# Schedule of the early expert-weight loads in the sync stream, and the split of the first layer norm's squares between Pool and PE

A Trainium2 kernel in raw Bass, reviewed for correctness before it was run.

## The reference

~~~python
import math
import jax, jax.numpy as jnp
from jax import lax
import numpy as np
D_MODEL = 1024
BATCH = 1
SEQ = 256
DEPTH = 1
DEC_BATCH = 8
DEC_SEQ = 1
PAST_LEN = 2048
PAGE_SIZE = 128
D_CONV = D_MODEL
CONV_W = 3
D_SSM = D_MODEL
SSM_H = 16
SSM_GROUPS = D_SSM // SSM_H
STATE_N = 64
DT_MIN = 0.001
DT_MAX = 0.1
N_EXPERTS = 64
TOP_K = 8
N_ROUTE_GROUPS = 8
TOPK_GROUPS = 4
D_EXPERT = 256
D_SHARED = 256
ROUTED_SCALE = 2.5
LN_EPS = 1e-5
ALPHA = (2.0 * DEPTH) ** 0.25
BETA = (8.0 * DEPTH) ** -0.25
D_IN = 3 * D_CONV + D_SSM + 2 * D_MODEL
kernel_name = "hybrid_shortconv_s5_moe_decode_step"
F32 = jnp.float32
def layer_norm(x, g, b):
    xf = x.astype(F32)
    mu = jnp.mean(xf, axis=-1, keepdims=True)
    var = jnp.mean(jnp.square(xf - mu), axis=-1, keepdims=True)
    y = (xf - mu) * lax.rsqrt(var + LN_EPS) * g.astype(F32) + b.astype(F32)
    return y.astype(x.dtype)
def short_conv(u, prev, w):
    L = u.shape[1]
    full = jnp.concatenate([prev.astype(u.dtype), u], axis=1)
    y = full[:, 0:L] * w[0]
    for k in range(1, CONV_W):
        y = y + full[:, k:k + L] * w[k]
    return y, full[:, L:]
def ssm_discretize(a_re, a_im, log_dt):
    dt = jnp.exp(log_dt.astype(F32))[:, None]
    ar = a_re.astype(F32)
    ai = a_im.astype(F32)
    mag = jnp.exp(ar * dt)
    lr = mag * jnp.cos(ai * dt)
    li = mag * jnp.sin(ai * dt)
    den = ar * ar + ai * ai
    fr = ((lr - 1.0) * ar + li * ai) / den
    fi = (li * ar - (lr - 1.0) * ai) / den
    return lr, li, fr, fi
def ssm_combine(e1, e2):
    a1r, a1i, b1r, b1i = e1
    a2r, a2i, b2r, b2i = e2
    return (a2r * a1r - a2i * a1i,
            a2r * a1i + a2i * a1r,
            a2r * b1r - a2i * b1i + b2r,
            a2r * b1i + a2i * b1r + b2i)
def ssm_branch(u, h0r, h0i, a_re, a_im, log_dt, b_re, b_im, c_re, c_im, d_skip):
    bsz, L, _ = u.shape
    uf = u.astype(F32)
    ug = uf.reshape(bsz, L, SSM_GROUPS, SSM_H)
    lr, li, fr, fi = ssm_discretize(a_re, a_im, log_dt)
    br = b_re.astype(F32)
    bi = b_im.astype(F32)
    bbr = fr[..., None] * br - fi[..., None] * bi
    bbi = fr[..., None] * bi + fi[..., None] * br
    xr = jnp.einsum('blgh,gnh->blgn', ug, bbr)
    xi = jnp.einsum('blgh,gnh->blgn', ug, bbi)
    h0r = h0r.astype(F32)
    h0i = h0i.astype(F32)
    xr = xr.at[:, 0].add(lr * h0r - li * h0i)
    xi = xi.at[:, 0].add(lr * h0i + li * h0r)
    ar = jnp.broadcast_to(lr, (1, L) + lr.shape)
    ai = jnp.broadcast_to(li, (1, L) + li.shape)
    _, _, hr, hi = lax.associative_scan(ssm_combine, (ar, ai, xr, xi), axis=1)
    y = (jnp.einsum('blgn,ghn->blgh', hr, c_re.astype(F32))
         - jnp.einsum('blgn,ghn->blgh', hi, c_im.astype(F32)))
    y = y.reshape(bsz, L, D_SSM) + d_skip.astype(F32) * uf
    return y, hr[:, -1], hi[:, -1]
def moe_ffn(x, w_router, router_bias, w_gate, w_up, w_down, ws_gate, ws_up, ws_down):
    bsz, L, D = x.shape
    t = x.reshape(-1, D)
    scores = jax.nn.sigmoid(t.astype(F32) @ w_router.astype(F32))
    biased = scores + router_bias.astype(F32)
    grp = biased.reshape(-1, N_ROUTE_GROUPS, N_EXPERTS // N_ROUTE_GROUPS)
    grp_score = jnp.sum(lax.top_k(grp, 2)[0], axis=-1)
    _, gidx = lax.top_k(grp_score, TOPK_GROUPS)
    gmask = jnp.sum(jax.nn.one_hot(gidx, N_ROUTE_GROUPS, dtype=F32), axis=-2)
    emask = jnp.repeat(gmask, N_EXPERTS // N_ROUTE_GROUPS, axis=-1)
    _, eidx = lax.top_k(jnp.where(emask > 0, biased, -jnp.inf), TOP_K)
    w = jnp.take_along_axis(scores, eidx, axis=-1)
    w = w / jnp.sum(w, axis=-1, keepdims=True) * ROUTED_SCALE
    comb = jnp.sum(jax.nn.one_hot(eidx, N_EXPERTS, dtype=F32) * w[..., None], axis=-2)
    h = jax.nn.silu(jnp.einsum('td,edf->tef', t, w_gate)) * jnp.einsum('td,edf->tef', t, w_up)
    routed = jnp.einsum('tef,efd->td', h * comb[..., None].astype(h.dtype), w_down)
    shared = (jax.nn.silu(t @ ws_gate) * (t @ ws_up)) @ ws_down
    return (routed + shared).reshape(bsz, L, D)
def hybrid_layer(x, conv_prev, h0r, h0i, p):
    split_at = [D_CONV, 2 * D_CONV, 3 * D_CONV, 3 * D_CONV + D_SSM, 3 * D_CONV + D_SSM + D_MODEL]
    proj = x @ p['w_in'] + p['b_in']
    bg, cg, xc, us, ga, gb = jnp.split(proj, split_at, axis=-1)
    conv_out, conv_new = short_conv(cg * xc, conv_prev, p['conv_w'])
    ya = (bg * conv_out) @ p['w_conv_out']
    ys, hr, hi = ssm_branch(us, h0r, h0i, p['a_re'], p['a_im'], p['log_dt'],
                            p['ssm_b_re'], p['ssm_b_im'], p['ssm_c_re'], p['ssm_c_im'], p['ssm_d'])
    z = jax.nn.gelu(ys).astype(x.dtype)
    glu = z * jax.nn.sigmoid(z @ p['w_glu'] + p['b_glu'])
    yb = glu @ p['w_ssm_out']
    m = jax.nn.sigmoid(ga) * ya + jax.nn.sigmoid(gb) * yb
    x = layer_norm(ALPHA * x + m @ p['w_o'], p['ln1_g'], p['ln1_b'])
    f = moe_ffn(x, p['w_router'], p['router_bias'], p['w_gate'], p['w_up'], p['w_down'],
                p['ws_gate'], p['ws_up'], p['ws_down'])
    x = layer_norm(ALPHA * x + f, p['ln2_g'], p['ln2_b'])
    return x, conv_new, hr, hi
def run_trunk(x, conv_st, re_st, im_st, params):
    convs, res, ims = [], [], []
    for l in range(DEPTH):
        p = {k: v[l] for k, v in params.items()}
        x, c, r, i = hybrid_layer(x, conv_st[l], re_st[l], im_st[l], p)
        convs.append(c)
        res.append(r)
        ims.append(i)
    return x, jnp.stack(convs), jnp.stack(res), jnp.stack(ims)
def setup_inputs(seed: int = 0) -> dict:
    key = jax.random.key(seed)
    ks = jax.random.split(key, 33)
    nrm = lambda k, s, sc: jax.random.normal(k, s, F32) * sc
    L_ = DEPTH
    n_idx = jnp.arange(STATE_N, dtype=F32)
    return {
        'x_prompt': nrm(ks[0], (BATCH, SEQ, D_MODEL), 1.0),
        'x_sample': nrm(ks[1], (DEC_BATCH, DEC_SEQ, D_MODEL), 1.0),
        'state_conv': nrm(ks[2], (L_, DEC_BATCH, CONV_W - 1, D_CONV), 0.5),
        'state_ssm_re': nrm(ks[3], (L_, DEC_BATCH, SSM_GROUPS, STATE_N), 0.5),
        'state_ssm_im': nrm(ks[4], (L_, DEC_BATCH, SSM_GROUPS, STATE_N), 0.5),
        'w_in': nrm(ks[5], (L_, D_MODEL, D_IN), D_MODEL ** -0.5),
        'b_in': nrm(ks[6], (L_, D_IN), 0.02),
        'conv_w': nrm(ks[7], (L_, CONV_W, D_CONV), CONV_W ** -0.5),
        'w_conv_out': nrm(ks[8], (L_, D_CONV, D_MODEL), D_CONV ** -0.5),
        'a_re': -0.5 * jnp.exp(nrm(ks[9], (L_, SSM_GROUPS, STATE_N), 0.01)),
        'a_im': math.pi * n_idx + nrm(ks[10], (L_, SSM_GROUPS, STATE_N), 0.01),
        'log_dt': jax.random.uniform(ks[11], (L_, SSM_GROUPS), F32, math.log(DT_MIN), math.log(DT_MAX)),
        'ssm_b_re': nrm(ks[12], (L_, SSM_GROUPS, STATE_N, SSM_H), (2.0 * SSM_H) ** -0.5),
        'ssm_b_im': nrm(ks[13], (L_, SSM_GROUPS, STATE_N, SSM_H), (2.0 * SSM_H) ** -0.5),
        'ssm_c_re': nrm(ks[14], (L_, SSM_GROUPS, SSM_H, STATE_N), STATE_N ** -0.5),
        'ssm_c_im': nrm(ks[15], (L_, SSM_GROUPS, SSM_H, STATE_N), STATE_N ** -0.5),
        'ssm_d': nrm(ks[16], (L_, D_SSM), 1.0),
        'w_glu': nrm(ks[17], (L_, D_SSM, D_SSM), D_SSM ** -0.5),
        'b_glu': nrm(ks[18], (L_, D_SSM), 0.02),
        'w_ssm_out': nrm(ks[19], (L_, D_SSM, D_MODEL), D_SSM ** -0.5),
        'w_o': nrm(ks[20], (L_, D_MODEL, D_MODEL), BETA * D_MODEL ** -0.5),
        'ln1_g': 1.0 + nrm(ks[21], (L_, D_MODEL), 0.02),
        'ln1_b': nrm(ks[22], (L_, D_MODEL), 0.02),
        'w_router': nrm(ks[23], (L_, D_MODEL, N_EXPERTS), D_MODEL ** -0.5),
        'router_bias': nrm(ks[24], (L_, N_EXPERTS), 0.01),
        'w_gate': nrm(ks[25], (L_, N_EXPERTS, D_MODEL, D_EXPERT), D_MODEL ** -0.5),
        'w_up': nrm(ks[26], (L_, N_EXPERTS, D_MODEL, D_EXPERT), D_MODEL ** -0.5),
        'w_down': nrm(ks[27], (L_, N_EXPERTS, D_EXPERT, D_MODEL), BETA * D_EXPERT ** -0.5),
        'ws_gate': nrm(ks[28], (L_, D_MODEL, D_SHARED), D_MODEL ** -0.5),
        'ws_up': nrm(ks[29], (L_, D_MODEL, D_SHARED), D_MODEL ** -0.5),
        'ws_down': nrm(ks[30], (L_, D_SHARED, D_MODEL), BETA * D_SHARED ** -0.5),
        'ln2_g': 1.0 + nrm(ks[31], (L_, D_MODEL), 0.02),
        'ln2_b': nrm(ks[32], (L_, D_MODEL), 0.02),
    }
def reference(x_prompt, x_sample, state_conv, state_ssm_re, state_ssm_im,
              w_in, b_in, conv_w, w_conv_out, a_re, a_im, log_dt,
              ssm_b_re, ssm_b_im, ssm_c_re, ssm_c_im, ssm_d, w_glu, b_glu, w_ssm_out, w_o,
              ln1_g, ln1_b, w_router, router_bias, w_gate, w_up, w_down,
              ws_gate, ws_up, ws_down, ln2_g, ln2_b):
    params = {
        'w_in': w_in, 'b_in': b_in, 'conv_w': conv_w, 'w_conv_out': w_conv_out,
        'a_re': a_re, 'a_im': a_im, 'log_dt': log_dt,
        'ssm_b_re': ssm_b_re, 'ssm_b_im': ssm_b_im, 'ssm_c_re': ssm_c_re, 'ssm_c_im': ssm_c_im,
        'ssm_d': ssm_d, 'w_glu': w_glu, 'b_glu': b_glu, 'w_ssm_out': w_ssm_out, 'w_o': w_o,
        'ln1_g': ln1_g, 'ln1_b': ln1_b, 'w_router': w_router, 'router_bias': router_bias,
        'w_gate': w_gate, 'w_up': w_up, 'w_down': w_down,
        'ws_gate': ws_gate, 'ws_up': ws_up, 'ws_down': ws_down,
        'ln2_g': ln2_g, 'ln2_b': ln2_b,
    }
    bsz = x_prompt.shape[0]
    zero_conv = jnp.zeros((DEPTH, bsz, CONV_W - 1, D_CONV), x_prompt.dtype)
    zero_ssm = jnp.zeros((DEPTH, bsz, SSM_GROUPS, STATE_N), F32)
    y_prompt, conv_p, re_p, im_p = run_trunk(x_prompt, zero_conv, zero_ssm, zero_ssm, params)
    y_sample, conv_s, re_s, im_s = run_trunk(x_sample, state_conv, state_ssm_re, state_ssm_im, params)
    return (y_prompt, y_sample, conv_p, re_p, im_p, conv_s, re_s, im_s)
_drawn_inputs = setup_inputs
def setup_inputs(seed=0):
    import zlib
    import numpy as np
    out = dict(_drawn_inputs(seed))
    spreads = {}
    factors = {'a_re': 8.0, 'b_glu': 7.341, 'ln2_g': 2.892, 'ln2_b': 2.741}
    for name, (base, spread) in spreads.items():
        noise = np.random.default_rng([zlib.crc32(name.encode()), seed]).standard_normal(out[name].shape)
        drawn = base * np.exp(spread * noise) if base else spread * noise
        out[name] = __import__('jax').numpy.asarray(drawn.astype(out[name].dtype))
    for name, factor in factors.items():
        out[name] = (out[name] * factor).astype(out[name].dtype)
    return out
~~~

## The kernel before

This version passed the check below.

Parts that the change does not touch are left out, as marked.

~~~python
from contextlib import ExitStack
import numpy as np
import concourse.bass as bass
from concourse import mybir
ALU = mybir.AluOpType
ACT = mybir.ActivationFunctionType
AX = mybir.AxisListType
F32 = mybir.dt.float32
I32 = mybir.dt.int32
BF16 = mybir.dt.bfloat16
P = 128
D = 1024
KC = D // P
LP = 256
NS = 8
T = LP + NS
G, H, N = 64, 16, 64
NT = G * N // P
PB = P // 32
SEG = 64
NSEG = LP // SEG
SS = NS // NSEG
ROW = SEG + SS
HC = KC // 2
E = 64
F = 256
FC = F // P
TOPK, RG, TOPG = 8, 8, 4
EG = E // RG
ROUTED_SCALE = 2.5
EPS = 1e-5
ALPHA = 2.0 ** 0.25
TC = 3
US, CG, XC, BG, GA, GB, CONV, GLU, SSM, OUT = (i * KC for i in range(10))
STRIPS = 10 * KC
RING = 4
UNIT = 2
UNITS = NT // UNIT
TURN_AT = 6
X_FROM = CG + 4
Y_AFTER = [41, 43, 45, 47, 49, 51, 53, 55]
GELU_AFTER = [47, 47, 47, 48, 50, 52, 54, 55]
X_PARTS = 4
V_BIN = 0
V_BGLU = V_BIN + 6 * KC
V_CW = V_BGLU + KC
V_D = V_CW + 3 * KC
V_LN = V_D + KC
V_ARE = V_LN + 4 * KC
V_AIM = V_ARE + NT
V_LDT = V_AIM + NT
V_RB = V_LDT + NT
NV = V_RB + E
EXP_C = [1.0 / 5040, 1.0 / 720, 1.0 / 120, 1.0 / 24, 1.0 / 6, 0.5, 1.0, 1.0]
LN2_HI, LN2_LO = 0.693359375, -2.12194440e-4
PI2_A, PI2_B, PI2_C = 6.28125, 1.9350051879882812e-03, 3.0199159819567e-07
MAGIC = 12582912.0
GONE = -1e30
# ... lines 59 to 67 left out
def build(nc, x_t, w_front, vecs, b_sm, c_sm, h0, conv_state, w_router, w_gu, w_dn,
          o_y, o_conv_p, o_conv_s, o_ssm_p, o_ssm_s):
    with ExitStack() as ctx:
        def sb(name, shape, dt=F32):
            return ctx.enter_context(nc.sbuf_tensor(name, shape, dt))
        def sem(name):
            return ctx.enter_context(nc.semaphore(name))
        def carve(flat, *shapes):
            at, out = 0, []
            for shape in shapes:
                n = int(np.prod(shape))
                names = "abcd"[:len(shape)]
                v = flat[:, at:at + n].rearrange(f"p ({' '.join(names)}) -> p {' '.join(names)}", **{m: k for m, k in zip(names, shape)})
                out.append(v)
                at += n
            assert at <= flat.shape[1], (at, flat.shape)
            return out
        SL = 64
        SLOTS = 4
        PAIRS = E // 2
        BIG = float(1 << 20)
        GU_BANK = 0
        SUM_BANKS = (1, 7, 4, 5)
        SUMS = len(SUM_BANKS)
        MEAN_BANK, SQUARE_BANK = (4, 2), (5, 6)
        SHARED_BANKS = (7, 4, 5, 1)
        TOTAL_BANK = 3
        LAST_BANKS = (3, 6, 1, 7, 0, 5, 4, 3)
        vec = sb("vec", [P, NV])
        ident = sb("ident", [P, P])
        ones = sb("ones", [P, P])
        tri = sb("tri", [P, P])
        tri16 = sb("tri16", [P, P], BF16)
        ones16 = sb("ones16", [P, P], BF16)
        mu = sb("mu", [P, 3, T])
        sml = sb("sml", [P, 24, NT])
        cst = sb("cst", [P, KC, 2, NS])
        rounds = sb("rounds", [P, 2], I32)
        idx = sb("idx", [P, 2], mybir.dt.uint32)
        xT = sb("xT", [P, KC, T])
        us = sb("us", [P, KC, T])
        cgb = sb("cgb", [P, KC, T])
        xcb = sb("xcb", [P, KC, T])
        bgb = sb("bgb", [P, KC, T])
        ring = sb("ring", [P, RING, KC, P])
        low = sb("low", [P, 6 * D])
        high = sb("high", [P, 2 * NT * T + 4096 + 2 * NT * SEG + NT * ROW + 2 * NT * 32 + 2 * NT * NS])
        b_in_sm, bb, bT = carve(low[:], (2, NT, 32), (2, NT, 32), (2, KC, P))
        prod_odd, = carve(low[:], (2, 4, UNIT * LP))
        gab, gbb = carve(low[:], (KC, T), (KC, T))
        xt, prod, cosT, sinT, decay, cS, h0s = carve(
            high[:], (2, NSEG, NT, ROW), (2, 4, UNIT * LP), (NT, SEG), (NT, SEG), (NT, ROW), (2, NT, 32), (2, NT, NS))
        x_rows, xg, dn_6, y_flat = carve(low[:], (D,), (KC, P), (FC, D), (2 * D,))
        y_terms, = carve(y_flat.bitcast(BF16)[:, 0:3 * D], (3, D))
        _, hT = carve(sml[:].rearrange("p a t -> p (a t)"), (64,), (FC, T))
        sil, wts = carve(mu[:].rearrange("p a t -> p (a t)"), (FC, T), (TC, E))
        hT_sl, h_sl, sil_sl = carve(mu[:].rearrange("p a t -> p (a t)"), (FC, 2 * SL), (F,), (F,))
        gu_ring, dn_ring, y_rest, _, gu_4 = carve(high[:], (SLOTS, KC, 2 * F), (SLOTS, FC, D), (D,), (64,), (KC, 2 * F))
        wr = y_rest[:, 0:KC * E].rearrange("p (k e) -> p k e", k=KC)
        xrow = [y_flat[:, 0:D], y_flat[:, D:2 * D], y_rest]
        scores, rt = carve(xg.rearrange("p k s -> p (k s)"), (TC, E), (4, TC, E))
        top8, cmp, before, scores_t = carve(x_rows, (TC, RG, 8), (TC, RG, RG), (RG, RG), (2 * P,))
        gu_5, = carve(ring[:].rearrange("p s k m -> p (s k m)"), (KC, 2 * F))
        dn_4, = carve(bgb[:].rearrange("p k t -> p (k t)"), (FC, D))
        dn_5, = carve(us[:].rearrange("p k t -> p (k t)"), (FC, D))
        dn_7, = carve(xcb[:].rearrange("p k t -> p (k t)"), (FC, D))
        SLOT_PAIRS = ((4, 5), (0, 1), (2, 3))
        DOWN_PAIRS = ((4, 5), (0, 1), (2, 3), (7, 5), (0, 1), (2, 3))
        gu = [gu_ring[:, i] for i in range(SLOTS)] + [gu_4, gu_5]
        dn = [dn_ring[:, i] for i in range(SLOTS)] + [dn_4, dn_5, dn_6, dn_7]
        val_flat, pos, s_flat, iota, pk_flat, small, group, token_no, sw_flat = carve(
            xT[:].rearrange("p k t -> p (k t)"), (TC * E * 3,), (TC, E), (2 * TC * SL,), (2, SL), (TC * E // 2,), (64,), (3, TC, RG), (T,), (T,))
        val, = carve(val_flat.bitcast(BF16), (TC, E, 2, 3))
        S, = carve(s_flat.bitcast(BF16), (2, TC, 2 * SL))
        sw, = carve(sw_flat.bitcast(BF16), (2, T))
        pk, = carve(pk_flat.bitcast(BF16), (TC, E))
        wr_g = y_flat[:, D:D + KC * E].rearrange("p (k e) -> p k e", k=KC)
        HT = T - P
        logits_t = y_flat[:, D + KC * E:D + KC * E + HT]
        sw_last, channel_sum, sw_sums = carve(xT[:].rearrange("p k t -> p (k t)"), (T,), (T,), (2, T))
        meta, dest, gain, row_sum = carve(sml[:].rearrange("p a t -> p (a t)"), (2, 2), (2, 1), (2, 1), (2, 1))
        r_, x1, sq = xcb[:], cgb[:], us[:]
        acc = x1
        POOL_SQUARES = 6
        strip_sums, weight_sum = (sml[:].rearrange("p a t -> p (a t)")[:, a:b] for a, b in ((0, KC * KC), (2 * NT, 2 * NT + KC)))
        tok = [P, P, NS]
        x_dram = nc.dram_tensor("x_rows_dram", [T, D], F32, kind="Internal").ap()
        tokid = small[:, 0:TC]
        router_bias = sml[:, 23, 0:1]
        psum = ctx.enter_context(nc.psum_tensor("banks", [P, 8, 512], F32))
        Y_BANK = (4, 5)
        X_BANKS = (psum[:, 0:2], psum[:, 2:4], psum[:, 4:6])
        scores_in = psum[:].rearrange("p b f -> p (b f)")[:, 6 * 512 - E:6 * 512 - E + TC * E].rearrange("p (c e) -> p c e", c=TC)
        s_vec, s_b, s_c, s_h0, s_cst = (sem(n) for n in ("vec_loaded", "b_loaded", "c_loaded", "h0_loaded", "cst_loaded"))
        slot_loaded = [sem(f"slot{i}_loaded") for i in range(RING)]
        x_in = [sem(f"x_part{i}_loaded") for i in range(X_PARTS)]
        second_strip = [sem(f"second_strip_half{h}_loaded") for h in range(2)]
        strips_done = sem("strips_done")
        bank_free = [sem(f"bank{i}_free") for i in range(2)]
        ident_ready = sem("ident_ready")
        before_ready = sem("before_ready")
        tri_ready = sem("tri_ready")
        acc_ready = sem("acc_ready")
        weights_ready = sem("weights_ready")
        weights_out = sem("weights_out")
        weights_read = sem("weights_read")
        scores_cleared = sem("scores_cleared")
        pool_own = sem("pool_own")
        dve_own = sem("dve_own")
        angles_ready = sem("angles_ready")
        sines_ready = sem("sines_ready")
        bb_ready = sem("bb_ready")
        bt_turned = sem("bt_turned")
        bt_ready = sem("bt_ready")
        negc_ready = sem("negc_ready")
        bx_ready = sem("bx_ready")
        bx_used = sem("bx_used")
        demod_done = sem("demod_done")
        xt_made = sem("xt_made")
        rot_done = sem("rot_done")
        scanned = sem("scanned")
        fin_ready = sem("final_states_ready")
        y_ready_ssm = sem("ssm_out_ready")
        y_used = sem("ssm_out_used")
        z_ready = sem("z_ready")
        v_ready = sem("v_ready")
        u_ready = sem("u_ready")
        glu_ready = sem("glu_ready")
        m_ready = sem("m_ready")
        conv_stored = sem("conv_stored")
        ssm_stored = sem("ssm_stored")
        centered = sem("centered")
        squared = sem("squared")
        stat_out = sem("stat_out")
        weights_summed = sem("out_weights_summed")
        mean_parts = sem("first_mean_parts_ready")
        squares_summed = sem("first_squares_summed")
        constants_ready = sem("router_constants_ready")
        var_ready = sem("var_ready")
        std_ready = sem("std_ready")
        x1_ready = sem("x1_ready")
        logits_ready = sem("logits_ready")
        scores_ready = sem("scores_ready")
        gained = sem("router_gained")
        bias_out = sem("router_bias_out")
        bias_ready = sem("router_bias_ready")
        logits_scaled = sem("logits_scaled")
        scores_turned = sem("scores_turned")
        x1_scaled = sem("x1_scaled")
        y_scaled = sem("y_scaled")
        router_loaded = sem("router_loaded")
        xrow_turned = sem("xrow_turned")
        xrow_ready = sem("xrow_ready")
        rows_stored = sem("rows_stored")
        picks_ready = sem("picks_ready")
        counted = sem("counted")
        lists_ready = sem("lists_ready")
        iotas_ready = sem("iotas_ready")
        gathers_cleared = sem("gathers_cleared")
        shared_gu = sem("shared_gu")
        shared_mid = sem("shared_gu_first_halves")
        shared_silu = sem("shared_silu")
        shared_h = sem("shared_h")
        shared_dn = sem("shared_dn")
        shared_used = sem("shared_used")
        gu_in = [[sem(f"gu_slot{i}_half{h}_loaded") for h in range(2)] for i in range(6)]
        dn_in = [sem(f"dn_slot{i}_loaded") for i in range(8)]
        dve_idx = sem("dve_idx")
        shifted = sem("positions_shifted")
        select_ready = sem("select_ready")
        selected = sem("selected")
        idx_ready = sem("idx_ready")
        gathered = [sem(f"gathered{i}") for i in range(2)]
        turned = sem("turned")
        xg_ready = sem("xg_ready")
        gu_mid = sem("gu_first_half_done")
        gu_done = sem("gu_done")
        silu_done = sem("silu_done")
        hx_ready = sem("hx_ready")
        dn_done = sem("dn_done")
        gain_ready = sem("gain_ready")
        first_term = sem("first_term_ready")
        rest_ready = sem("rest_ready")
        second_term = sem("second_term_ready")
        y_split = sem("y_split")
        last_dn = sem("last_dn_half_done")
        last_rows = sem("last_rows_ready")
        shared_first = sem("shared_first_chunk_done")
        shared_added = sem("shared_first_chunk_added")
        channels_summed = sem("channels_summed")
        rows_summed = sem("rows_summed")
        rows_moved = sem("rows_moved")
        h_turned = sem("h_turned")
        hT_ready = sem("hT_ready")
        numbers_ready = sem("token_numbers_ready")
        sw_ready = sem("sw_ready")
        combined = sem("combined")
        added = sem("added")
        y_ready = sem("y_ready")
        stored = sem("stored")
        def over_segments(table, k):
            return table[:, UNIT * k:UNIT * k + UNIT].rearrange("p (o t) s -> p o t s", o=1).broadcast_to([P, NSEG, UNIT, SEG])
        def by_segments(ap):
            return ap.rearrange("p t (g s) -> p g t s", s=SEG)
        def half_prod(k, i):
            return (prod, prod_odd)[k // 2 % 2][:, k % 2, i].rearrange("p (g t s) -> p g t s", t=UNIT, s=SEG)
        def sine_product(c, u, r):
            return prod[:, c % 2, 2 * u + r].rearrange("p (g t s) -> p g t s", t=UNIT, s=SEG)
        def prompt_part(r, k):
            return xt[:, r, :, UNIT * k:UNIT * k + UNIT, 0:SEG]
        def samples(ap):
            return ap.rearrange("p t (g i) -> p g t i", i=SS)
        def strip_count(n):
            return 16 * (n // RING + (0 if n % RING < 2 else 1))
        with nc.Block() as block:
            PER_TURN = 6
            TURNS = (PAIRS - 2) // PER_TURN
            MORE = (6, 5, 5, 6)
            MOST = TURNS + sum(MORE)
            assert 2 + PER_TURN * TURNS == PAIRS and len(MORE) == T // SL
            def n_turns(eng):
                eng.wait_ge(lists_ready, 1)
                return eng.value_load(rounds[0:1, 0:1], min_val=TURNS, max_val=MOST)
            HALVES = [slice(D // 2 * h, D // 2 * (h + 1)) for h in range(2)]
            @block.sync
            def _(sp):
                for i in range(X_PARTS):
                    part = slice(KC // X_PARTS * i, KC // X_PARTS * (i + 1))
                    sp.dma_start(xT[:, part], x_t[:, part]).then_inc(x_in[i], 16)
                    sp.dma_start(ring[:, 0, part], w_front[0, :, P * part.start:P * part.stop]).then_inc(x_in[i], 16)
                    if i == 0:
                        sp.dma_start(vec[:], vecs).then_inc(s_vec, 16)
                for h in range(2):
                    sp.dma_start(ring[:, 1, HC * h:HC * h + HC], w_front[1, :, P * HC * h:P * HC * (h + 1)]).then_inc(second_strip[h], 16)
                sp.dma_start(ring[:, 2], w_front[2]).then_inc(slot_loaded[2], 16)
                sp.dma_start(b_in_sm, b_sm).then_inc(s_b, 16)
                sp.dma_start(ring[:, 3], w_front[3]).then_inc(slot_loaded[3], 16)
                sp.dma_start(h0s, h0).then_inc(s_h0, 16)
                sp.dma_start(cst[:], conv_state).then_inc(s_cst, 16)
                sp.dma_start(cS, c_sm).then_inc(s_c, 16)
                def load_gu(s, w, halves=range(2)):
                    for h in halves:
                        sp.dma_start(gu[s][:, HC * h:HC * h + HC], w[:, HC * 2 * F * h:HC * 2 * F * (h + 1)]).then_inc(gu_in[s][h], 16)
                parts = [("gu", 2, 0), ("dn", 2, 0), ("gu", 3, 1), ("dn", 3, 1), ("gu", 0, 4), ("dn", 4, 2), ("gu", 4, 2), ("dn", 5, 3), ("gu", E, 3), ("dn", E, 6)]
                for n in range(RING, STRIPS):
                    sp.wait_ge(strips_done, n - RING + 1)
                    if n - RING >= OUT:
                        sp.wait_ge(weights_summed, n - RING - OUT + 1)
                    sp.dma_start(ring[:, n % RING], w_front[n]).then_inc(slot_loaded[n % RING], 16)
                    if n == CONV + RING:
                        sp.wait_ge(u_ready, 1)
                        sp.dma_start(o_conv_p, cgb[:, :, LP - 2:LP]).then_inc(conv_stored, 16)
                        sp.dma_start(o_conv_s[:, :, 0], cst[:, :, 1]).then_inc(conv_stored, 16)
                        sp.dma_start(o_conv_s[:, :, 1], cgb[:, :, LP:T]).then_inc(conv_stored, 16)
                    if n == GLU + 2:
                        sp.wait_ge(fin_ready, 4)
                        sp.dma_start(o_ssm_p, sml[:, 18:20]).then_inc(ssm_stored, 16)
                        sp.dma_start(o_ssm_s, h0s).then_inc(ssm_stored, 16)
                        sp.wait_ge(y_ready_ssm, KC)
                        sp.dma_start(wr, w_router).then_inc(router_loaded, 16)
                    if n > GLU + 2 and (n % 2 == 0 and n < STRIPS - 2 or n == STRIPS - 1):
                        kind, e, s = parts.pop(0)
                        if s == 4:
                            sp.wait_ge(ssm_stored, 16 * 2)
                        if kind == "gu":
                            load_gu(s, w_gu[e])
                        else:
                            sp.dma_start(dn[s], w_dn[e]).then_inc(dn_in[s], 16)
                sp.wait_ge(strips_done, STRIPS)
                sp.wait_ge(weights_summed, KC)
                load_gu(5, w_gu[1])
                sp.dma_start(dn[4], w_dn[0]).then_inc(dn_in[4], 16)
                sp.wait_ge(stat_out, 2)
                sp.dma_start(dn[5], w_dn[1]).then_inc(dn_in[5], 16)
                sp.wait_ge(x1_scaled, KC)
                sp.dma_start(dn[7], w_dn[6]).then_inc(dn_in[7], 16)
                for c in range(TC):
                    sp.wait_ge(xrow_ready, c + 1)
                    sp.dma_start(x_dram[c * P:c * P + tok[c]], xrow[c][0:tok[c]]).then_inc(rows_stored, 16)
                sp.wait_ge(shared_mid, 1)
                sp.wait_ge(gathered[0], 16)
                load_gu(3, w_gu[5], [0])
                sp.wait_ge(shared_gu, 2 * FC)
                load_gu(3, w_gu[5], [1])
                def refill(it, slots, downs, experts):
                    for h, through in enumerate((gu_mid, gu_done)):
                        sp.wait_ge(through, it + 1)
                        for s, e in zip(slots, experts):
                            sp.dma_start(gu[s][:, HC * h:HC * h + HC], w_gu[bass.ds(e, 1), :, HC * 2 * F * h:HC * 2 * F * (h + 1)].rearrange("o p f -> (o p) f")).then_inc(gu_in[s][h], 16)
                    sp.wait_ge(dn_done, it + 1)
                    for s, e in zip(downs, experts):
                        if s is not None:
                            sp.dma_start(dn[s], w_dn[bass.ds(e, 1)].rearrange("o p f -> (o p) f")).then_inc(dn_in[s], 16)
                sp.wait_ge(lists_ready, 1)
                refills = sp.value_load(rounds[0:1, 1:2], min_val=TURNS - 1, max_val=MOST - 1)
                for it in range(5):
                    refill(it, SLOT_PAIRS[it % 3], DOWN_PAIRS[(it + 3) % 6] if it else (None, 5), [2 * it + 6, 2 * it + 7])
                with sp.Fori(0, refills) as q:
                    for k in range(5, 5 + PER_TURN):
                        refill(q * PER_TURN + k, SLOT_PAIRS[k % 3], DOWN_PAIRS[(k + 3) % 6], [(q * (2 * PER_TURN) + (2 * k + 6 + j)) % E for j in range(2)])
                for h in range(KC // 2):
                    sp.wait_ge(y_ready, 2 * h + 2)
                    sp.dma_start(o_y[:, 2 * h:2 * h + 2], x1[:, 2 * h:2 * h + 2]).then_inc(stored, 16)
                sp.wait_ge(conv_stored, 16 * 3)
                sp.wait_ge(ssm_stored, 16 * 2)
                sp.wait_ge(stored, 16 * (KC // 2))
            @block.gpsimd
            def _(pool):
                st = Steps(pool, pool_own)
                st.did(pool.memset(ones[:], 1.0))
                st.did(pool.memset(ones16[:], 1.0))
                st.settle()
                pool.affine_select(out=ident[:], in_=ones[:], pattern=[[-1, P]], compare_op=ALU.is_equal,
                                   fill=0.0, base=0, channel_multiplier=1).then_inc(ident_ready, 1)
                pool.affine_select(out=tri[:], in_=ones[:], pattern=[[1, P]], compare_op=ALU.is_gt,
                                   fill=0.0, base=0, channel_multiplier=-1).then_inc(before_ready, 1)
                pool.wait_ge(s_c, 16)
                pool.tensor_scalar(cS[:, 1], cS[:, 1], -1.0, None, ALU.mult).then_inc(negc_ready, 1)
                for k in range(UNITS):
                    pool.wait_ge(demod_done, k + 1)
                    pool.tensor_tensor(prompt_part(0, k), half_prod(k, 0), half_prod(k, 1), ALU.add)
                    pool.tensor_tensor(prompt_part(1, k), half_prod(k, 2), half_prod(k, 3), ALU.subtract).then_inc(xt_made, 1)
                pool.wait_ge(scanned, 1)
                for r in range(2):
                    pool.tensor_copy(samples(h0s[:, r]), xt[:, r, :, :, SEG:ROW]).then_inc(fin_ready, 1)
                pool.wait_ge(router_loaded, 16)
                pool.wait_ge(y_ready_ssm, KC)
                for k in range(KC):
                    pool.tensor_scalar(wr_g[:, k], wr[:, k], vec[:, V_LN + k:V_LN + k + 1], None, ALU.mult).then_inc(gained, 1)
                pool.wait_ge(glu_ready, 1)
                pool.memset(scores_t, 0.5).then_inc(scores_cleared, 1)
                pool.affine_select(out=before, in_=ones[:, 0:RG * RG].rearrange("p (g h) -> p g h", g=RG), pattern=[[1, RG], [-1, RG]],
                                   compare_op=ALU.is_gt, fill=0.0, base=0, channel_multiplier=0).then_inc(before_ready, 1)
                for k in range(1, POOL_SQUARES):
                    pool.wait_ge(squared, k + 1)
                    if k > 1:
                        pool.wait_ge(squares_summed, k - 1)
                    pool.tensor_tensor(sq[:, 0], sq[:, 0], sq[:, k], ALU.add).then_inc(squares_summed, 1)
                pool.wait_ge(strips_done, STRIPS)
                for b in range(2):
                    pool.wait_ge(bank_free[b], STRIPS // 2)
                for u in range(2):
                    pool.iota(iota[:, u].rearrange("p (a c b) -> p a c b", a=2, c=8), pattern=[[32, 2], [1 - 2 * u, 8], [8, 4]], base=7 * u,
                              channel_multiplier=0, allow_small_or_imprecise_dtypes=True).then_inc(iotas_ready, 1)
                pool.iota(tokid, pattern=[[P, TC]], base=1, channel_multiplier=1, allow_small_or_imprecise_dtypes=True).then_inc(iotas_ready, 1)
                pool.memset(pk, 0.0).then_inc(constants_ready, 1)
# ... lines 414 to 440 left out
            def _(act):
# ... lines 442 to 468 left out
                def gelu(c):
                    act.wait_ge(y_used, c + 1)
                    act.activation(us[:, c], us[:, c], ACT.Gelu_apprx_tanh).then_inc(z_ready, 1)
                for n in range(CONV - 1, GLU):
                    if n >= CONV:
                        act.wait_ge(strips_done, n + 1)
                        act.activation(bgb[:, n % KC], psum[:, 6 + n % 2, 0:T], ACT.Copy).then_inc(bank_free[n % 2], 1)
                    for c in range(KC):
                        if GELU_AFTER[c] == n:
                            gelu(c)
                for n in range(GLU, SSM):
                    act.wait_ge(strips_done, n + 1)
                    act.activation(xcb[:, n % KC], psum[:, 6 + n % 2, 0:T], ACT.Sigmoid,
# ... lines 482 to 518 left out
                def visit(it, u, first=False, last=False):
                    act.wait_ge(gu_done, it + 1)
                    if first:
                        act.wait_ge(shared_h, FC)
                    else:
                        act.wait_ge(hx_ready, it)
                    act.activation(sil_sl, psum[:, GU_BANK, 0:F], ACT.Silu).then_inc(silu_done, 1)
# ... lines 526 to 550 left out
            def _(dve):
# ... lines 552 to 555 left out
                V = vec
                a_re, a_im, ldt = (V[:, c:c + NT] for c in (V_ARE, V_AIM, V_LDT))
                S_ = [sml[:, i] for i in range(24)]
# ... lines 559 to 618 left out
                while m < SEG:
# ... lines 620 to 633 left out
                    do(dve.tensor_scalar(ws, t2, 2.0, None, ALU.mult))
                    vc, vs, wc, ws = wc, ws, (S_[16] if wc is S_[14] else S_[14]), (S_[17] if ws is S_[15] else S_[15])
                    m *= 2
                carry_re, carry_im = S_[20], S_[21]
# ... lines 638 to 650 left out
                def turned_back(c, r):
                    for j in range(2):
# ... lines 653 to 657 left out
                        with_cos, with_sin = ((0, 3), (2, 1))[r]
                        if c > 1 and r == 0:
                            dve.wait_ge(xt_made, k - 3)
                        dve.wait_ge(bx_ready, nth + 1)
# ... lines 662 to 748 left out
                for b in range(2):
                    dve.wait_ge(bank_free[b], GLU // 2)
                do(dve.tensor_tensor(bgb[:], bgb[:], gab, ALU.mult))
                do(dve.tensor_reduce(mu[:, 2], xT[:].rearrange("p k t -> p t k"), AX.X, ALU.add))
                do(dve.tensor_scalar(mu[:, 2], mu[:, 2], ALPHA, None, ALU.mult))
                dve.wait_ge(z_ready, KC)
                dve.wait_ge(conv_stored, 16 * 3)
                for n in range(GLU, SSM):
                    dve.wait_ge(bank_free[n % 2], n // 2 + 1)
                    dve.tensor_tensor(cgb[:, n % KC], us[:, n % KC], xcb[:, n % KC], ALU.mult).then_inc(glu_ready, 1)
# ... lines 759 to 775 left out
                dve.wait_ge(m_ready, KC)
                for n in range(OUT, STRIPS - 1):
                    residual(n)
                    if n + 3 < STRIPS:
                        sum_weights(n + 3)
                    if n + 3 == STRIPS - 1:
                        dve.wait_ge(weights_summed, KC)
                        do(dve.tensor_reduce(weight_sum, strip_sums.rearrange("p (n k) -> p k n", n=KC), AX.X, ALU.add))
                        sum_inputs(0, 3)
                    if n + 2 == STRIPS - 1:
                        sum_inputs(3, KC)
                        dve.sem_inc(mean_parts, 1)
                for b in range(2):
                    dve.wait_ge(bank_free[b], STRIPS // 2 - b)
                def center(nth, src, n):
                    dve.wait_ge(stat_out, 2 * nth + 1)
# ... lines 792 to 806 left out
                for n in range(KC - 1):
                    center(0, r_, n)
                dve.wait_ge(strips_done, STRIPS)
                dve.scalar_tensor_tensor(r_[:, KC - 1], mu[:, 1], -1.0 / D, psum[:, 6 + (STRIPS - 1) % 2, 0:T], ALU.mult, ALU.add).then_inc(centered, 1)
                dve.wait_ge(centered, KC)
                dve.sem_inc(bank_free[(STRIPS - 1) % 2], 1)
                deviation(0)
                dve.wait_ge(logits_ready, 1)
# ... lines 815 to 915 left out
                def visit(it, u, before=None, last=False):
                    dve.wait_ge(idx_ready, it + 1)
                    dve.tensor_scalar(sw_last if last else sw[:, u], token_no, meta[:, u, 1:2], None, ALU.is_equal).then_inc(sw_ready, 1)
                    dve.tensor_copy(gain[:, u], meta[:, u, 0:1]).then_inc(gain_ready, 1)
                    if not last:
# ... lines 921 to 972 left out
            def _(pe):
                def strip(n, rhs, rhs_ready=None, between=None):
# ... lines 975 to 977 left out
                    for k in range(KC):
                        if rhs_ready is not None:
                            pe.wait_ge(rhs_ready, k + 1)
                        if n == 0 and k % (KC // X_PARTS) == 0:
                            pe.wait_ge(x_in[k // (KC // X_PARTS)], 16 * 2)
                        if n == 1 and k % HC == 0:
                            pe.wait_ge(second_strip[k // HC], 16)
                        ins = pe.matmul(psum[:, 6 + n % 2, 0:T], ring[:, n % RING, k], rhs[:, k], start=(k == 0), stop=(k == KC - 1))
# ... lines 986 to 1014 left out
                for n in range(US, CG):
# ... lines 1016 to 1022 left out
                    strip(n, xT)
                for n in range(CG, GLU):
                    def inputs_between(k, n=n):
                        if k % HC == HC - 1:
# ... lines 1027 to 1031 left out
                    if n == CONV:
                        pe.wait_ge(v_ready, 1)
                    strip(n, xT if n < CONV else xcb, between=inputs_between if X_FROM <= n < X_FROM + KC else None)
                    if n in Y_AFTER:
                        outputs(Y_AFTER.index(n))
                for n in range(GLU, SSM):
                    strip(n, us, rhs_ready=z_ready if n == GLU else None)
                for n in range(SSM, OUT):
                    strip(n, cgb, rhs_ready=glu_ready if n == SSM else None)
                def column_sum(k, src, bank):
                    return pe.matmul(psum[:, bank, 0:T], ones[:], src[:, k], start=(k == 0), stop=(k == KC - 1))
                def mean_between(k):
                    if k == 3:
                        pe.wait_ge(mean_parts, 1)
                        pe.matmul(psum[:, MEAN_BANK[0], 0:T], ones[:], mu[:, 2], start=True, stop=True).then_inc(stat_out, 1)
                for n in range(OUT, STRIPS):
                    strip(n, bgb, rhs_ready=m_ready if n == OUT else None, between=mean_between if n == STRIPS - 1 else None)
                def sum_squares(nth):
                    for k in range(KC):
# ... lines 1051 to 1060 left out
                logits(0, HC)
                for k in range(POOL_SQUARES, KC):
                    pe.wait_ge(squared, k + 1)
                    pe.matmul(psum[:, SQUARE_BANK[0], 0:T], ones[:], sq[:, k], start=(k == POOL_SQUARES), stop=False)
                pe.wait_ge(squares_summed, POOL_SQUARES - 1)
                pe.matmul(psum[:, SQUARE_BANK[0], 0:T], ones[:], sq[:, 0], start=False, stop=True).then_inc(stat_out, 1)
                logits(HC, KC).then_inc(logits_ready, 1)
# ... lines 1068 to 1078 left out
                def shared_in(f, first, end):
                    for k in range(first, end):
                        ins = pe.matmul(psum[:, SHARED_BANKS[f], 0:T], gu[3][:, k, f * P:f * P + P], x1[:, k], start=(k == 0), stop=(k == KC - 1))
                    if end == KC:
                        ins.then_inc(shared_gu, 1)
# ... lines 1084 to 1105 left out
                for c in range(TC + 1):
                    for b in range(min(c + 1, TC)):
                        ins = pe.matmul(psum[:, 6, c * E:c * E + E] if c < TC else psum[:, TOTAL_BANK, 0:E], tri16[:] if b == c else ones16[:], pk[:, b], start=(b == 0), stop=(b == min(c, TC - 1)))
                ins.then_inc(counted, 1)
                def select_part(u, q, out):
# ... lines 1111 to 1140 left out
                def combine_chunk(n, u, bank, shared=False):
                    for term in range(3):
                        ins = pe.matmul(psum[:, bank, 0:T], y_terms[:, term, n * P:n * P + P], sw[:, u], start=(term == 0 and not shared), stop=(term == 2))
                    ins.then_inc(combined, 1)
                def shared_down(n, bank, alone=False):
                    for f in range(FC):
                        ins = pe.matmul(psum[:, bank, 0:T], dn[6][:, f, n * P:n * P + P], hT[:, f], start=(f == 0), stop=(alone and f == FC - 1))
                    return ins
                def combine(u, first, shared):
# ... lines 1150 to 1156 left out
                def visit(it, u, slots, downs, loaded, first_down=None, before=None, gathers=None, shared=None):
                    pe.wait_ge(xg_ready, it + 1)
                    for k in range(KC):
                        for j in range(2):
                            if k % HC == 0:
                                pe.wait_ge(gu_in[slots[j]][k // HC], loaded + (16 if slots[j] == 3 else 0))
                            ins = pe.matmul(psum[SL * j:SL * j + SL, GU_BANK, :], xg[:, k, SL * j:SL * j + SL], gu[slots[j]][:, k],
                                            start=(k == 0), stop=(k == KC - 1))
                        if k == HC - 1:
# ... lines 1166 to 1186 left out
                    for j in range(2):
                        pe.wait_ge(dn_in[downs[j]], loaded if downs[j] != 4 and downs[j] != 7 else first_down)
                    pe.wait_ge(hT_ready, it + 1)
                    if before is not None:
# ... lines 1191 to 1200 left out
                def turn_of_pairs(q, shared):
                    for k in range(1, 1 + PER_TURN):
                        visit(q * PER_TURN + k, k % 2, SLOT_PAIRS[k % 3], DOWN_PAIRS[k % 6], q * 32 + (16 * (k // 3) + 16), q * 16 + (16 if k == 3 else 32),
                              before=q * (PER_TURN * KC) + KC * (k - 1), gathers=q * 48 + 16 * ((k + 1) // 2 + 1), shared=k if shared else None)
                earlier = pe.value_load(rounds[0:1, 1:2], min_val=TURNS - 1, max_val=MOST - 1)
                visit(0, 0, SLOT_PAIRS[0], DOWN_PAIRS[0], 16, 16, gathers=16)
# ... lines 1207 to 1232 left out
def kernel(x_prompt, x_sample, state_conv, state_ssm_re, state_ssm_im,
# ... lines 1234 to 1274 left out
    arrays = {
# ... lines 1276 to 1282 left out
        "w_router": a(w_router)[0].reshape(KC, P, E).transpose(1, 0, 2),
        "w_gu": np.concatenate([experts_in(w_gate[0], w_up[0], E), experts_in(ws_gate[0], ws_up[0], 1)], axis=0),
        "w_dn": np.concatenate([experts_out(w_down[0], E), experts_out(ws_down[0], 1)], axis=0),
    }
# ... lines 1287 to 1289 left out
    for name in arrays:
        arrays[name] = np.ascontiguousarray(arrays[name])
        args[name] = nc.dram_tensor(name, arrays[name].shape, F32, kind="ExternalInput").ap()
    for name, shape in outs.items():
        args[name] = nc.dram_tensor(name, shape, F32, kind="ExternalOutput").ap()
# ... lines 1295 to 1305 left out
~~~

## The change

The change spreads the early loads of expert and shared weights more evenly over the front strips. Each gate/up matrix goes as two half loads, and one piece is issued behind every strip load from strip 59 on, so that all fifteen pieces are in flight well before the front weights end. It also lowers `POOL_SQUARES` from 6 to 4, so Pool folds four channel chunks of squares and PE sums the other four directly, which shortens the Pool chain ahead of the variance.

~~~diff
--- before.py
+++ after.py
@@ -147,9 +147,9 @@
         sw_last, channel_sum, sw_sums = carve(xT[:].rearrange("p k t -> p (k t)"), (T,), (T,), (2, T))
         meta, dest, gain, row_sum = carve(sml[:].rearrange("p a t -> p (a t)"), (2, 2), (2, 1), (2, 1), (2, 1))
         r_, x1, sq = xcb[:], cgb[:], us[:]
         acc = x1
-        POOL_SQUARES = 6
+        POOL_SQUARES = 4
         strip_sums, weight_sum = (sml[:].rearrange("p a t -> p (a t)")[:, a:b] for a, b in ((0, KC * KC), (2 * NT, 2 * NT + KC)))
         tok = [P, P, NS]
         x_dram = nc.dram_tensor("x_rows_dram", [T, D], F32, kind="Internal").ap()
         tokid = small[:, 0:TC]
@@ -308,8 +308,9 @@
                 def load_gu(s, w, halves=range(2)):
                     for h in halves:
                         sp.dma_start(gu[s][:, HC * h:HC * h + HC], w[:, HC * 2 * F * h:HC * 2 * F * (h + 1)]).then_inc(gu_in[s][h], 16)
                 parts = [("gu", 2, 0), ("dn", 2, 0), ("gu", 3, 1), ("dn", 3, 1), ("gu", 0, 4), ("dn", 4, 2), ("gu", 4, 2), ("dn", 5, 3), ("gu", E, 3), ("dn", E, 6)]
+                pieces = [(kind, e, s, h) for kind, e, s in parts for h in range(2 if kind == "gu" else 1)]
                 for n in range(RING, STRIPS):
                     sp.wait_ge(strips_done, n - RING + 1)
                     if n - RING >= OUT:
                         sp.wait_ge(weights_summed, n - RING - OUT + 1)
@@ -324,14 +325,14 @@
                         sp.dma_start(o_ssm_p, sml[:, 18:20]).then_inc(ssm_stored, 16)
                         sp.dma_start(o_ssm_s, h0s).then_inc(ssm_stored, 16)
                         sp.wait_ge(y_ready_ssm, KC)
                         sp.dma_start(wr, w_router).then_inc(router_loaded, 16)
-                    if n > GLU + 2 and (n % 2 == 0 and n < STRIPS - 2 or n == STRIPS - 1):
-                        kind, e, s = parts.pop(0)
-                        if s == 4:
+                    if n > GLU + 2 and pieces:
+                        kind, e, s, h = pieces.pop(0)
+                        if s == 4 and h == 0:
                             sp.wait_ge(ssm_stored, 16 * 2)
                         if kind == "gu":
-                            load_gu(s, w_gu[e])
+                            load_gu(s, w_gu[e], [h])
                         else:
                             sp.dma_start(dn[s], w_dn[e]).then_inc(dn_in[s], 16)
                 sp.wait_ge(strips_done, STRIPS)
                 sp.wait_ge(weights_summed, KC)
~~~

## The check

The check is the build for the chip, then a run in the instruction-level simulator with its race detector on. The run must end, and the outputs must be finite and agree with the reference within bounds. The ways it can end:

A. it passes
B. a data race: two accesses to the same memory (SBUF, PSUM or DRAM) that nothing orders, a PSUM bank conflict among them
C. a semaphore race: a wait that different increments can meet, or an increment or clear that is not ordered with a wait and can change what the wait sees
D. deadlock or hang: instructions wait on each other for ever, whether the build finds the cycle, the simulator stops, or the run times out
E. NaN or inf turns up in an output or on the way
F. wrong values: finite, but they differ from the reference by more than the check allows
G. a read of memory that was never written or still holds another tile's data, or an access out of bounds
H. the build refuses the kernel: no space, an operand or instruction that the hardware rules do not allow, or a check of the builder such as low-precision accumulation
I. the chip stops the program with an error

## The review, before the run

**Schedule of the pieces.** The strip bases are GLU=56, SSM=64, OUT=72 and STRIPS=80. `parts` holds five gu and five dn entries, which gives 15 pieces. `if n > GLU + 2 and pieces` issues them at n = 59..73:
- gu slot 0 at 59 and 60, dn 0 at 61
- gu 1 at 62 and 63, dn 1 at 64
- gu 4 at 65 and 66, dn 2 at 67
- gu 2 at 68 and 69, dn 3 at 70
- gu 3 at 71 and 72, dn 6 at 73

The old rule put them at n = 60, 62, ..., 76, and the last one, `("dn", E, 6)`, at n = 79.

**Pieces in `high`.** The gu ring covers floats 0..16384, all of it `xt`. The dn ring covers 16384..24576, which is the tail of `xt`, `prod`, `cosT` and part of `sinT`. Before the first piece, at n = 58, sync waits `fin_ready` 4 and `y_ready_ssm` KC, so the scan, the rotation and the output matmuls are finished. These are safe at the earlier strips too.

`gu_4` covers 25664..29760, over `decay`, `cS` and `h0s`. Its first half still waits `ssm_stored` 32, and the second half follows in program order, so dropping the wait for h=1 is safe. `wr` at 24576..25088 is not touched by dn 3, which ends at 24576.

**Piece in `low`: the least trusted place.** `dn_6` follows `x_rows` (1024) and `xg` (1024) and takes floats 2048..4096 of `low`. `gab, gbb, = carve(low[:], (KC, T), (KC, T))` puts `gab` at 0..2112 and `gbb` at 2112..4224, so `dn_6` covers nearly all of the second gate. `gbb[:, k]` starts at 2112 + 264k; chunk 6 is 3696..3960 and chunk 7 starts at 3960.

The reference needs sigmoid(gb) times yb, and yb exists only when the SSM strips 64..71 leave PSUM. The lines that apply the gate are left out, but chunk k cannot be gated before strip 64+k is done.

At n = 73 the only fresh guard is `sp.wait_ge(strips_done, n - RING + 1)`, that is 70, so strips 0..69 are done. Strips 70 and 71 may not have run. With two banks alternating, strip 69 could start only once strip 67 was evacuated, so at best the gates through chunk 3 are known to be read. Chunks 4..7 at 3168..4224 are still to be read while the DMA writes 2048..4096.

The `weights_summed` wait starts only at n = 76, and no `m_ready` wait stands on sync. The ring load issued just before on the same queue orders nothing against the engine that reads the gate.

The old slot was safe. At n = 79 sync had seen `strips_done` 76, and strip 72 (`rhs_ready=m_ready if n == OUT`) waits all eight `m_ready`. The first safe n for this piece is 76, where the wait is for 73.

**POOL_SQUARES = 4.** Pool runs k = 1..3 and makes three increments of `squares_summed`. PE waits `POOL_SQUARES - 1` = 3. PE sums k = 4..7 with `start=(k == POOL_SQUARES)` and then adds `sq[:, 0]` with stop, so all eight chunks are counted once. Pool writes only `sq[:, 0]`, and PE reads it after the third increment. The change in summation order is only rounding.

**Counts.** Each gu half and each dn slot in `parts` still gets exactly one increment of 16 in this loop, so `loaded` and the extra 16 for slot 3 hold. All 15 pieces are issued before n = 79. No new wait depends on later work of sync, so no cycle appears.

**Shapes.** `load_gu(s, w_gu[e], [h])` uses the existing half slices. Dtypes and capacities are unchanged.

The first failure should be an unordered DMA write of `dn_6` against the reads of `gbb`. If the load landed before those reads, the gate values would be spoiled and the outputs would be wrong.

A 3%, B 91%, C 1%, D 1%, E 1%, F 2%, G 1%, H 0%, I 0%.

Forecast: B

## The result

The version failed with a data race.

~~~text
RaceCondition: Single-core race (core 0)
WRITE(low) without proper synchronization with prior op READ(low) which is DVE instruction #445, but this WRITE is only synchronized with DVE instructions through #444. The current op is SDMA packets on HWDGE queue of SP (qSPDynamicHW) engines 0,1,2,3,4,5,6,7,8,9,10,11,12,13,14,15 (#107 on engine 0).
Prior Instruction I-1827 : DVE TensorTensor wait:S[bank1_free]>=34 out=[dt.float32@bgb_set+792:[[2112, 128], [1, 264]]] in=[dt.float32@low_set+2904:[[6144, 128], [1, 264]], dt.float32@bgb_set+792:[[2112, 128], [1, 264]]] op=AluOpType.add  update:S[m_ready]++1
Current Instruction I-233 :  SP DMACopy out=[dt.float32@low_set+2048:[[6144, 128], [1, 2048]]] in=[dt.float32@w_dn_set+16777216:[[2048, 128], [1, 2048]]] queue=qSPDynamicHW mode=Copy oob_is_err=True cce_op=AluOpType.bypass single_packet=False ant_dge_precooked=True  update:S[dn_slot6_loaded]+=16
~~~

## The repair

A later version passed the same check. Against the failing version:

~~~diff
--- before.py
+++ after.py
@@ -320,19 +320,19 @@
                         sp.dma_start(o_conv_p, cgb[:, :, LP - 2:LP]).then_inc(conv_stored, 16)
                         sp.dma_start(o_conv_s[:, :, 0], cst[:, :, 1]).then_inc(conv_stored, 16)
                         sp.dma_start(o_conv_s[:, :, 1], cgb[:, :, LP:T]).then_inc(conv_stored, 16)
                     if n == GLU + 2:
                         sp.wait_ge(fin_ready, 4)
                         sp.dma_start(o_ssm_p, sml[:, 18:20]).then_inc(ssm_stored, 16)
                         sp.dma_start(o_ssm_s, h0s).then_inc(ssm_stored, 16)
                         sp.wait_ge(y_ready_ssm, KC)
                         sp.dma_start(wr, w_router).then_inc(router_loaded, 16)
-                    if n > GLU + 2 and pieces:
+                    if n > GLU + 2 and (len(pieces) > 1 or n == STRIPS - 1):
                         kind, e, s, h = pieces.pop(0)
                         if s == 4 and h == 0:
                             sp.wait_ge(ssm_stored, 16 * 2)
                         if kind == "gu":
                             load_gu(s, w_gu[e], [h])
                         else:
                             sp.dma_start(dn[s], w_dn[e]).then_inc(dn_in[s], 16)
                 sp.wait_ge(strips_done, STRIPS)
                 sp.wait_ge(weights_summed, KC)
~~~

## Why

**The fault.** `x_rows, xg, dn_6, y_flat = carve(low[:], (D,), (KC, P), (FC, D), (2 * D,))` puts `dn_6` at floats 2048..4096 of `low`. `gab, gbb = carve(low[:], (KC, T), (KC, T))` puts `gbb` at 2112..4224 of the same buffer. The load of `dn_6` must therefore wait until the vector engine has finished with `gbb`.

The changed condition `if n > GLU + 2 and pieces:` issues one piece at every strip load from n = 59. The ten entries of `parts` become fifteen pieces, so the last, `("dn", E, 6)`, goes out at n = 73. There `sp.wait_ge(strips_done, n - RING + 1)` asks for 70, so strips 0..69 are done.

**How the message arises.**
- The write is `out=low_set+2048`, 2048 elements, from `w_dn_set+16777216`. That offset is 64 × 128 × 2048, the matrix of index E, so it is this piece.
- The read is at `low_set+2904` = 2112 + 3 × 264, which is chunk 3 of `gbb`. It is an add into `bgb` at 792 = 3 × 264, and it raises `m_ready`.
- The add waits for `bank1_free>=34`. Strip 67 is the 34th odd strip, so the wait is for the release of its bank.
- Strip 69 uses the same bank, so the same release lets it start. Strip 69 and the add of chunk 3 can then run side by side.
- Sync follows strip 69 through `strips_done`. Nothing it has waited for follows the add. This agrees with "only synchronized with DVE instructions through #444", with the add as #445.

That #444 is the instruction which frees the bank, and that strip 69 waits for that release, is inferred; the lines that issue the gate arithmetic and the strip's wait for its bank are left out. Chunks 4..7 come later in the same stage and lie wholly or partly inside `dn_6`, so they were exposed too. The message names one conflict.

**The repair.** `if n > GLU + 2 and (len(pieces) > 1 or n == STRIPS - 1):` issues fourteen pieces at n = 59..72 and holds the last until n = 79. There the wait is for 76, so strip 72 is done. Strip 72 is called with `rhs_ready=m_ready if n == OUT`, and `pe.wait_ge(rhs_ready, k + 1)` reaches 8 over its eight chunks. The add named in the message raises `m_ready`, so every such add precedes the load. This is a real order through semaphores, so it cures the fault and does not merely hide it from the checker.

**What has nothing to do with it.** `POOL_SQUARES = 4`, the half loads through `load_gu(s, w_gu[e], [h])`, the `h == 0` guard and the earlier places of the other fourteen pieces all stay in the version that passed.

**Not settled.** The arithmetic allows the piece from n = 76, where the wait is for 73; not run. No run shows what values the failing version would have produced.

## On a chip

Yes, it could do harm: the skill page "Trainium Architecture — The Big Picture" says that engines synchronise only through semaphores and that unsynchronised access to the same memory is a real hazard. If the load landed before the later chunks of `gbb` were consumed, weights would stand in place of gate data and the outputs would be wrong, with nothing in the code to raise an error. Whether it would land in time is shown by no run.

## The review in hindsight

The review was right in letter and place. The deciding step was to overlay the two carvings of `low`, then put n = 73 into `sp.wait_ge(strips_done, n - RING + 1)` and ask which vector-engine reads a count of 70 covers. Comparing with the old slot at n = 79, which reaches `m_ready` through strip 72, confirmed it.

One detail was off. The review said "at best the gates through chunk 3 are known to be read" and named chunks 4..7 as the danger. The tool named chunk 3: the bank release covers the work on strip 67's bank, while an add that waits for that release still reads the same part of `gbb`. That add is among the lines left out, but `m_ready` as the signal of the finished sum already suggested that `bank_free` was not the last event for a chunk.

The review also misquoted the carve line, with a comma after `gbb` that the code does not have.

## What to carry to other kernels

When a load is moved earlier, list every view carved from the destination buffer and find the last reader and the last writer of each; then check that the waits passed at the new trip reach both. A signal that frees a PSUM bank does not show that an SBUF buffer used in the same stage is free: a later instruction released by the same signal may still read that buffer. A guard that exists only because a transfer was issued late can disappear when a queue of transfers is compacted, so check each element at its new trip, the last one included.
